# A change to a kernel

A Trainium2 kernel in Tile for eight cores. Each change is traced through the code before it is run; then its result is given, and at the end why.

## The inputs

From the reference program:

~~~python
D_MODEL = 1024
BATCH = 1
SEQ = 512
DEPTH = 1
A_HEADS = 8
A_HEAD_DIM = 64
A_WIDTH = A_HEADS * A_HEAD_DIM
MOBA_BLOCK = 256
MOBA_TOPK = 3
MOBA_QCHUNK = 32
ROPE_THETA = 10000.0
B_HEADS = 4
B_HEAD_DIM = 128
B_WIDTH = B_HEADS * B_HEAD_DIM
MLSTM_CHUNK = 64
CONV_WIDTH = 4
D_FF = ((8 * D_MODEL + 3 * 256 - 1) // (3 * 256)) * 256
NORM_EPS = 1e-6
IN_SIZES = [A_WIDTH, A_WIDTH, A_WIDTH,
            2 * B_WIDTH,
            B_WIDTH, B_WIDTH,
            B_HEADS, B_HEADS,
            D_MODEL, D_MODEL]
IN_WIDTH = sum(IN_SIZES)
IN_SPLITS = [int(s) for s in np.cumsum(IN_SIZES)[:-1]]
kernel_name = "moba_mlstm_gated_hybrid"
_drawn_inputs = setup_float32
def setup_float32(seed: int = 0) -> dict:
    key = jax.random.key(0)
    ks = jax.random.split(key, 16)
    nrm = jax.random.normal
    f32 = jnp.float32
    return {
        "x": nrm(ks[0], (BATCH, SEQ, D_MODEL), f32),
        "norm_mix_g": 1.0 + 0.02 * nrm(ks[1], (DEPTH, D_MODEL), f32),
        "w_in": nrm(ks[2], (DEPTH, D_MODEL, IN_WIDTH), f32) * D_MODEL ** -0.5,
        "conv_w": nrm(ks[3], (DEPTH, CONV_WIDTH, 2 * B_WIDTH), f32) * CONV_WIDTH ** -0.5,
        "b_igate": 0.1 * nrm(ks[4], (DEPTH, B_HEADS), f32),
        "b_fgate": jnp.linspace(3.0, 6.0, B_HEADS, dtype=f32)[None, :] + 0.1 * nrm(ks[5], (DEPTH, B_HEADS), f32),
        "mlstm_norm_g": 1.0 + 0.02 * nrm(ks[6], (DEPTH, B_WIDTH), f32),
        "w_proj_a": nrm(ks[7], (DEPTH, A_WIDTH, D_MODEL), f32) * A_WIDTH ** -0.5,
        "w_proj_b": nrm(ks[8], (DEPTH, B_WIDTH, D_MODEL), f32) * B_WIDTH ** -0.5,
        "w_out": nrm(ks[9], (DEPTH, D_MODEL, D_MODEL), f32) * D_MODEL ** -0.5,
        "norm_ffn_g": 1.0 + 0.02 * nrm(ks[10], (DEPTH, D_MODEL), f32),
        "w_gate_up": nrm(ks[11], (DEPTH, D_MODEL, 2 * D_FF), f32) * D_MODEL ** -0.5,
        "w_down": nrm(ks[12], (DEPTH, D_FF, D_MODEL), f32) * D_FF ** -0.5,
        "norm_final_g": 1.0 + 0.02 * nrm(ks[13], (D_MODEL,), f32),
    }
def setup_float32(seed=0):
    import zlib
    import numpy as np
    out = dict(_drawn_inputs(seed))
    spreads = {}
    factors = {'norm_mix_g': 4.548,
     'b_igate': 64.0,
     'mlstm_norm_g': 21.373,
     'norm_ffn_g': 4.1,
     'norm_final_g': 7.515}
    for name, (base, spread) in spreads.items():
        noise = np.random.default_rng([zlib.crc32(name.encode()), seed]).standard_normal(out[name].shape)
        drawn = base * np.exp(spread * noise) if base else spread * noise
        out[name] = __import__('jax').numpy.asarray(drawn.astype(out[name].dtype))
    for name, factor in factors.items():
        out[name] = (out[name] * factor).astype(out[name].dtype)
    return out
def setup_inputs():
    return {k: jnp.asarray(v).astype(jnp.bfloat16) for k, v in setup_float32(0).items()}
~~~

## The kernel

This version passes the check below.

~~~python
import ml_dtypes
import numpy as np
import concourse.bass as bass
from concourse import mybir
from concourse.libnrt import PhysicalAddress, get_dma_mask_from_physical, logical_to_physical_core_id
F32 = mybir.dt.float32
BF = mybir.dt.bfloat16
ACT = mybir.ActivationFunctionType
ALU = mybir.AluOpType
AX = mybir.AxisListType
EPS = 1e-6
GROUPS = [list(range(8))]
def input_shard_spec():
    r8 = ("core_a", "core_b", "hbm")
    r4 = ("core_a", "core_b")
    return {
        "b_igate": (None, r4),
        "b_fgate": (None, r4),
        "mlstm_norm_g": (None, r8),
        "w_down": (None, r8, None),
    }
def _tables():
    r = np.arange(128)
    half = 32
    inv = 10000.0 ** (-np.arange(half, dtype=np.float64) / half)
    ang = np.arange(512, dtype=np.float64)[None, :] * inv[r % 32][:, None]
    cos = np.cos(ang)
    sin = np.sin(ang) * np.where((r % 64) < 32, 1.0, -1.0)[:, None]
    swap = np.zeros((128, 128))
    swap[(r // 64) * 64 + (r + 32) % 64, r] = 1.0
    bf = np.concatenate([swap, cos, sin], axis=1)
    both16 = (r[:, None] % 16 == r[None, :] % 16).astype(np.float32)
    return bf.astype(ml_dtypes.bfloat16), both16
def kernel(tc, ins, outs):
    nc = tc.nc
    V, S, G, PE = nc.vector, nc.scalar, nc.gpsimd, nc.tensor
    tab_bf, tab_f = _tables()
    cbf_d = nc.inline_tensor(tab_bf, name="tab_bf")
    cf_d = nc.inline_tensor(tab_f, name="tab_f")
    ENG = mybir.EngineType
    with tc.sbuf_pool(name="sb", bufs=1) as sb, tc.sbuf_pool(name="tmp", bufs=3) as tmp, \
            tc.psum_pool(name="ps", bufs=1) as pp, \
            tc.manual_schedule(engines={ENG.PE, ENG.DVE, ENG.Activation, ENG.Pool, ENG.SP}):
        def tf(name, shape=(128, 512)):
            return tmp.tile(list(shape), F32, name=name, tag="f")
        def tl(name, shape, dt=BF):
            return sb.tile(shape, dt, name=name)
        def ps(bank, shape=(128, 512), dt=F32):
            return pp.tile(list(shape), dt, name=f"b{bank}", tag=f"b{bank}")
        Ya = tl("Ya", [64, 8, 64])
        Yb = tl("Yb", [64, 8, 64])
        Ys = tl("Ys", [64, 8, 1], F32)
        Gt = tl("Gt", [128, 8, 2, 64])
        Qk = tl("Qk", [128, 2, 512])
        Uf = [tl(f"Uf{c}", [128, 2, 8, 64]) for c in range(4)]
        R1 = tl("R1", [128, 4], F32)
        Acc = [tl(f"Acc{j}", [128, 8, 128]) for j in range(3)]
        Al = [tl(f"Al{h}", [128, 8, 64]) for h in range(2)]
        OutT = [tl(f"OutT{j}", [128, 1024]) for j in range(3)]
        Ol = [tl(f"Ol{h}", [128, 512]) for h in range(2)]
        x_sb = tl("x_sb", [128, 4, 1024])
        xv = ins["x"][0].rearrange("(j p) c -> p j c", p=128)
        gmr = tl("gmr", [8, 128])
        def ld(dst, src):
            nc.sync.dma_start(out=dst, in_=src)
        ld(gmr[:], ins["norm_mix_g"][0].rearrange("(k p) -> k p", p=128))
        for q in range(4):
            (nc.scalar if q % 2 == 0 else nc.sync).dma_start(out=x_sb[:, :, q * 256:(q + 1) * 256],
                                                             in_=xv[:, :, q * 256:(q + 1) * 256])
        S.preload_act_table_set("natural_log_exp_and_others")
        pid = nc.sync.partition_id()
        hd = pid // 2
        par = nc.tensor.partition_id() % 2
        W = ins["w_in"][0].rearrange("(k p) c -> p k c", p=128)
        w1 = tl("w1", [128, 8, 192])
        wif = tl("wif", [128, 8, 8])
        wqk = tl("wqk", [128, 8, 128])
        wq1 = tl("wq1", [128, 8, 128])
        wgg = tl("wgg", [128, 8, 256])
        half = (pid % 2) * 512 + hd * 128
        ld(wq1[:], W[:, :, bass.ds(half + 1536, 128)])
        cwr = tl("cwr", [4, 128])
        ld(cwr[:], ins["conv_w"][0][:, bass.ds(half, 128)])
        ld(wif[:], W[:, :, 3584:3592])
        ld(wqk[:, :, 0:64], W[:, :, bass.ds(pid * 64, 64)])
        ld(wqk[:, :, 64:128], W[:, :, bass.ds(pid * 64 + 512, 64)])
        cbf = tl("cbf", [128, 1152])
        ld(cbf[:], cbf_d[:])
        swap, cosT, sinT = cbf[:, 0:128], cbf[:, 128:640], cbf[:, 640:1152]
        ld(w1[:, :, 0:64], W[:, :, bass.ds(pid * 64 + 1024, 64)])
        ld(w1[:, :, 64:128], W[:, :, bass.ds(pid * 64 + 2560, 64)])
        ld(w1[:, :, 128:192], W[:, :, bass.ds(pid * 64 + 3072, 64)])
        ld(wgg[:], W[:, :, bass.ds(pid * 256 + 3592, 256)])
        wa = tl("wa", [128, 4, 1024])
        wb = tl("wb", [128, 4, 1024])
        wo = tl("wo", [128, 8, 1024])
        Wa = ins["w_proj_a"][0].rearrange("(k p) c -> p k c", p=128)
        Wb = ins["w_proj_b"][0].rearrange("(k p) c -> p k c", p=128)
        Wo = ins["w_out"][0].rearrange("(k p) c -> p k c", p=128)
        for k in range(0, 4, 2):
            ld(wb[:, k:k + 2], Wb[:, k:k + 2])
        xo = tl("xo", [128, 512])
        gl16 = tl("gl16", [128, 128])
        gll = tl("gll", [128, 2, 64])
        wg = tl("wg", [128, 8, 352])
        wu = tl("wu", [128, 8, 352])
        wd = tl("wd", [128, 3, 1024])
        WG = ins["w_gate_up"][0].rearrange("(k p) c -> p k c", p=128)
        def hold(*aps):
            for a in aps:
                G.memset(a, 0.0)
        def load_mid():
            hold(wa[0:1, 0:4, 0:1], wo[0:1, 0:6, 0:1])
            for k in range(0, 4, 2):
                ld(wa[:, k:k + 2], Wa[:, k:k + 2])
            for k in range(0, 6, 2):
                ld(wo[:, k:k + 2], Wo[:, k:k + 2])
            for h in range(2):
                for j in range(4):
                    ld(xo[h * 64 + j * 16:h * 64 + (j + 1) * 16, :],
                       ins["x"][0][bass.ds(pid * 16 + j * 128, 16), h * 512:(h + 1) * 512])
        def load_wo(k):
            hold(wo[0:1, k:k + 2, 0:1])
            ld(wo[:, k:k + 2], Wo[:, k:k + 2])
        def load_late():
            hold(wg[0:1, 0:8, 0:1], wu[0:1, 0:8, 0:1])
            for c in range(2):
                for w, o in ((wg, 0), (wu, 2816)):
                    for k in (2 * c, 2 * c + 4):
                        ld(w[:, k:k + 2], WG[:, k:k + 2, bass.ds(pid * 352 + o, 352)])
        def load_down():
            G.memset(wd[0:1, :, 0:1], 0.0)
            ld(wd[:, 0:2], ins["w_down"][0][0:256].rearrange("(k p) c -> p k c", p=128))
            ld(wd[0:96, 2], ins["w_down"][0][256:352])
        idb = tl("idb", [128, 128])
        G.memset(idb[:], 1.0)
        G.affine_select(out=idb[:], in_=idb[:], pattern=[[-1, 128]], compare_op=ALU.is_equal,
                        fill=0.0, base=0, channel_multiplier=1)
        ident = idb[:]
        wrm = tl("wrm", [128, 512])
        V.memset(wrm[:], 0.0)
        zer = tl("zer", [128, 512], F32)
        V.memset(zer[:], 0.0)
        onesf = tl("onesf", [128, 128], F32)
        V.memset(onesf[:], 1.0)
        zp = tl("zp", [128, 515])
        V.memset(zp[:, 0:3], 0.0)
        vab = tl("vab", [128, 4, 2, 65])
        V.memset(vab[:, :, 0, 64:65], 2.0)
        V.memset(vab[:, :, 1, 64:65], 1.0)
        vhd = nc.vector.partition_id() // 2
        gfr = tl("gfr", [8, 128])
        bif16 = tl("bif16", [128, 2])
        gml16 = tl("gml16", [128, 64])
        nc.gpsimd.dma_start(out=bif16[:, 0:1], in_=ins["b_igate"][0].partition_broadcast(128))
        nc.gpsimd.dma_start(out=bif16[:, 1:2], in_=ins["b_fgate"][0].partition_broadcast(128))
        G.dma_start(out=gfr[:], in_=ins["norm_ffn_g"][0].rearrange("(k p) -> k p", p=128))
        nc.gpsimd.dma_start(out=gml16[:], in_=ins["mlstm_norm_g"][0].partition_broadcast(128))
        epsc = tl("epsc", [128, 1], F32)
        G.memset(epsc[:], EPS)
        mhalf = tl("mhalf", [128, 4], F32)
        G.memset(mhalf[:], -0.5)
        identf = tl("identf", [128, 128], F32)
        G.tensor_copy(identf[:], idb[:])
        trif = tl("trif", [128, 128], F32)
        G.memset(trif[:], 1.0)
        G.affine_select(out=trif[:], in_=trif[:], pattern=[[1, 128]], compare_op=ALU.is_ge,
                        fill=0.0, base=0, channel_multiplier=-1)
        mask = tl("mask", [128, 128])
        G.memset(mask[:], 0.0)
        G.affine_select(out=mask[:], in_=mask[:], pattern=[[-1, 128]], compare_op=ALU.is_ge,
                        fill=-1e30, base=0, channel_multiplier=1)
        hts = [tl(f"ht{j}", [128, 384]) for j in range(4)]
        for h in hts:
            G.memset(h[:, 352:384], 0.0)
        bif = tl("bif", [128, 2], F32)
        G.tensor_copy(bif[:], bif16[:])
        gml = tl("gml", [128, 64], F32)
        G.tensor_scalar(gml[:], gml16[:], 0.5, None, op0=ALU.mult)
        gm = tl("gm", [128, 8], F32)
        cf16 = tl("cf16", [128, 128], F32)
        G.dma_start(out=cf16[:], in_=cf_d[:])
        with tc.collective(
            replica_groups=GROUPS,
            shared_outs=[t[:] for t in [Ya, Yb, Ys, Gt, Qk, R1] + Uf + Acc + Al + OutT + Ol],
            sems=21,
        ) as cc:
            s_ya, s_yb, s_q, s_r1 = cc.sems[:4]
            s_g, s_u, s_r, s_o = cc.sems[4:6], cc.sems[6:10], cc.sems[10:15], cc.sems[15:20]
            s_ys = cc.sems[20]
            def bcast(dst, src, sem, acq, **kw):
                n = cc.remote_dma_broadcast_einops(dst, src, remote_sem=sem, **kw)
                cc.wait_inc(sem, n, acquire=[acq])
            def a2a_rows(dst, src, sem):
                bcast(dst[:], src[:], sem, dst[:], rearrange="R (S p) j f -> S (j p) R f", sizes=dict(S=8, p=16))
            def warm(bank, n):
                wm = ps(bank)
                for _ in range(n):
                    PE.matmul(wm[:], ident, wrm[:], start=True, stop=True)
            warm(0, 4)
            gmp = ps(6, (128, 8), BF)
            PE.transpose(gmp[:], gmr[:], idb[0:8, 0:8])
            V.tensor_copy(gm[:], gmp[:])
            uT = tl("uT", [128, 8, 512])
            ssq = tl("ssq", [128, 2, 4], F32)
            junk = tl("junk", [128, 512])
            junk2 = tl("junk2", [128, 512])
            for k in range(8):
                tp = ps((k + 1) % 8, (128, 512), BF)
                for j in range(4):
                    PE.transpose(tp[:, j * 128:(j + 1) * 128], x_sb[:, j, k * 128:(k + 1) * 128], ident)
                V.tensor_scalar(uT[:, k], tp[:], gm[:, k:k + 1], None, op0=ALU.mult)
                if k % 4 == 3:
                    for j in range(4 if k == 3 else 2):
                        S.activation(junk[:], x_sb[:, j, (k // 4) * 512:(k // 4 + 1) * 512], ACT.Square,
                                     accum_out=ssq[:, k // 4, j:j + 1])
            for j in range(2, 4):
                V.scalar_tensor_tensor(junk2[:], x_sb[:, j, 512:1024], 1.0, x_sb[:, j, 512:1024],
                                       op0=ALU.mult, op1=ALU.mult, accum_out=ssq[:, 1, j:j + 1])
            warm(1, 2)
            sst = tl("sst", [128, 4], F32)
            V.tensor_tensor(sst[:], ssq[:, 0], ssq[:, 1], ALU.add)
            lnx = tl("lnx", [128, 4], F32)
            rs = tl("rs", [128, 4], F32)
            S.activation(lnx[:], sst[:], ACT.Ln, scale=1.0 / 1024, bias=epsc[:])
            S.activation(rs[:], lnx[:], ACT.Exp, scale=-0.5)
            rs05 = tl("rs05", [128, 4], F32)
            G.tensor_scalar(rs05[:], rs[:], 0.5, None, op0=ALU.mult)
            rs8 = tl("rs8", [128, 4], F32)
            G.tensor_scalar(rs8[:], rs[:], 0.125, None, op0=ALU.mult)
            def proj(w, z, ks=range(8)):
                for k in ks:
                    PE.matmul(z[:], w[:, k], uT[:, k], start=(k == 0), stop=(k == 7))
                return z
            zq1 = proj(wq1, ps(1))
            tp = ps(7, (128, 16), BF)
            PE.transpose(tp[:, 0:4], cwr[:], idb[0:4, 0:4])
            PE.transpose(tp[:, 8:16], gfr[:], idb[0:8, 0:8])
            cw = tl("cw", [128, 4])
            V.tensor_copy(cw[:], tp[:, 0:4])
            gf = tl("gf", [128, 8], F32)
            V.tensor_copy(gf[:], tp[:, 8:16])
            dg = tl("dg", [128, 4, 128])
            G.tensor_tensor(dg[:], ident.unsqueeze(1).to_broadcast([128, 4, 128]),
                            cw[:].unsqueeze(2).to_broadcast([128, 4, 128]), ALU.mult)
            zif = tl("zif", [128, 4, 2], F32)
            zip_ = ps(2, (128, 4, 8))
            for j in range(4):
                for k in range(8):
                    PE.matmul(zip_[:, j], uT[:, k, j * 128:(j + 1) * 128], wif[:, k], start=(k == 0), stop=(k == 7))
            rbp = ps(3)
            for j in range(4):
                PE.transpose(rbp[:, j * 128:(j + 1) * 128], rs[:, j:j + 1].to_broadcast([128, 128]), identf[:])
            V.tensor_tensor(zif[:],
                            zip_[:].rearrange("p j (a h) -> p j a h", a=2)[:, :, :, bass.ds(vhd, 1)]
                            .rearrange("p j a h -> p j (a h)"),
                            rs[:].unsqueeze(2).to_broadcast([128, 4, 2]), ALU.mult)
            xf = tl("xf", [128, 4], F32)
            V.tensor_scalar(xf[:], zif[:, :, 1], bif[:, 1:2], None, op0=ALU.add)
            nab = tl("nab", [128, 4], F32)
            V.scalar_tensor_tensor(nab[:], xf[:], -1.0, xf[:], op0=ALU.mult, op1=ALU.min)
            ef = tl("ef", [128, 4], F32)
            S.activation(ef[:], nab[:], ACT.Exp)
            rb = tl("rb", [128, 512], F32)
            l1 = tl("l1", [128, 4], F32)
            S.activation(l1[:], ef[:], ACT.Ln, bias=1.0)
            S.copy(rb[:], rbp[:])
            S.preload_act_table_set("exp_and_others")
            lf = tl("lf", [128, 4], F32)
            V.scalar_tensor_tensor(lf[:], xf[:], 0.0, l1[:], op0=ALU.min, op1=ALU.subtract)
            inc = tl("inc", [128, 4], F32)
            V.tensor_tensor_scan(inc[:], onesf[:, 0:4], lf[:], 0.0, op0=ALU.mult, op1=ALU.add)
            V.tensor_tensor(zp[:, 3:515], zq1[:], rb[:], ALU.mult)
            zqk = ps(2)
            proj(wqk, zqk, range(4))
            Fp = ps(7)
            PE.matmul(Fp[:, 0:4], trif[:], lf[:], start=True, stop=False)
            PE.matmul(Fp[:, 1:4], onesf[:], inc[:, 0:3], start=False, stop=True)
            proj(wqk, zqk, range(4, 8))
            Fs = tl("Fs", [128, 4], F32)
            V.tensor_copy(Fs[:], Fp[:, 0:4])
            aa = tl("aa", [128, 4], F32)
            V.scalar_tensor_tensor(aa[:], zif[:, :, 0], bif[:, 0:1], Fs[:], op0=ALU.add, op1=ALU.subtract)
            abp = ps(1)
            for j in range(4):
                PE.transpose(abp[:, j * 128:(j + 1) * 128], aa[:, j:j + 1].to_broadcast([128, 128]), identf[:])
            cv = ps(6)
            for t in range(4):
                PE.matmul(cv[:], dg[:, t], zp[:, t:t + 512], start=(t == 0), stop=(t == 3))
            ra = tl("ra", [128, 512])
            rbb = tl("rbb", [128, 512])
            V.tensor_tensor(ra[:], zqk[:], cosT, ALU.mult)
            V.tensor_tensor(rbb[:], zqk[:], sinT, ALU.mult)
            rp = ps(3)
            PE.matmul(rp[:], ident, ra[:], start=True, stop=False)
            PE.matmul(rp[:], swap, rbb[:], start=False, stop=True)
            g1s = [ps(4, (128, 2, 256)), ps(5, (128, 2, 256))]
            og = tl("og", [128, 4, 64], F32)
            def g1(j):
                for k in range(8):
                    PE.matmul(g1s[j // 2][:, j % 2, 0:192], uT[:, k, j * 128:(j + 1) * 128], w1[:, k],
                              start=(k == 0), stop=(k == 7))
            def vevac(b):
                for j in (2 * b, 2 * b + 1):
                    S.activation(vab[:, j, :, 0:64], g1s[b][:, j % 2, 0:128].rearrange("p (a d) -> p a d", a=2),
                                 ACT.Copy, scale=rs[:, j:j + 1])
                    S.activation(og[:, j], g1s[b][:, j % 2, 128:192], ACT.Tanh, scale=rs05[:, j:j + 1])
            Mb = tl("Mb", [128, 512], F32)
            V.tensor_tensor_scan(Mb[:], zer[:], abp[:], 0.0, op0=ALU.max, op1=ALU.max)
            qT = tl("qT", [64, 512])
            kT = tl("kT", [64, 512])
            th = tf("th")
            S.activation(th[:], cv[:], ACT.Tanh, scale=0.5)
            S.copy(qT[:], rp[0:64])
            V.scalar_tensor_tensor(Qk[:, 0], th[:], 1.0, cv[:], op0=ALU.add, op1=ALU.mult)
            V.tensor_tensor(kT[:], rp[64:128], rb[64:128], ALU.mult)
            g1(0)
            g1(1)
            Md = [tl(f"Md{j}", [128, 512 - 128 * j], F32) for j in range(4)]
            Wm = [tl(f"Wm{j}", [128, 512 - 128 * j], F32) for j in range(4)]
            dia = tl("dia", [128, 4, 128], F32)
            for j in range(4):
                n = 512 - 128 * j
                G.affine_select(out=Md[j][:], in_=Mb[:, 128 * j:], pattern=[[1, n]],
                                compare_op=ALU.is_ge, fill=1e30, base=0, channel_multiplier=-1)
                S.activation(Wm[j][:], Md[j][:], ACT.Exp, scale=-1.0, bias=aa[:, j:j + 1])
                if j == 0:
                    for arm in tc.SwitchCoreId([ENG.Pool]):
                        peer = logical_to_physical_core_id(arm.logical ^ 1, arm.node_id_4) % 128
                        dst = PhysicalAddress.from_phys(peer, node_id=arm.node_id_4)
                        cc.remote_dma(Qk[:, 1], Qk[:, 0], remote_sem=s_q, pid=dst.pnc, routing_id=dst.rid,
                                      dma_engine_mask=0xFFFF)
                    cc.wait_inc(s_q, 16, acquire=[Qk[:, 1]])
                    load_mid()
            G.affine_select(out=dia[:], in_=Mb[:].rearrange("p (j t) -> p j t", j=4), pattern=[[0, 4], [1, 128]],
                            compare_op=ALU.is_ge, fill=1e30, base=0, channel_multiplier=-1)
            nmx = tl("nmx", [128, 4], F32)
            sps = [ps(2), ps(6), ps(7), ps(1)]
            Ps = [tl(f"P{j}", [128, 128 * (j + 1)]) for j in range(4)]
            for j in range(4):
                n = (j + 1) * 128
                PE.matmul(sps[j][:, 0:n], qT[:, j * 128:n], kT[:, 0:n], start=True, stop=False)
                PE.matmul(sps[j][:, j * 128:n], ident, mask[:], start=False, stop=True)
                V.reduce_max(nmx[:, j:j + 1], sps[j][:, 0:n], axis=AX.X, negate=True)
                if j % 2:
                    V.tensor_tensor(nmx[:, j - 1:j + 1], nmx[:, j - 1:j + 1], rs8[:, j - 1:j + 1], ALU.mult)
                    for i in (j - 1, j):
                        S.activation(Ps[i][:], sps[i][:, 0:(i + 1) * 128], ACT.Exp, scale=rs8[:, i:i + 1],
                                     bias=nmx[:, i:i + 1])
                if j == 1:
                    vevac(0)
            G.tensor_scalar(og[:, 0:2], og[:, 0:2], 1.0, None, op0=ALU.add)
            G.tensor_tensor(og[:, 0:2], og[:, 0:2], gml[:].unsqueeze(1).to_broadcast([128, 2, 64]), ALU.mult)
            g1(2)
            csc = 0.25 * 128 ** -0.5
            Pm = []
            mp13 = ps(3)
            mps = [ps(0)[:], mp13[:, 0:384], sps[0][:, 128:384], mp13[:, 384:512]]
            for j in range(4):
                PE.matmul(mps[j], Qk[:, bass.ds(1 - par, 1), j * 128:(j + 1) * 128].rearrange("c o n -> c (o n)"),
                          Qk[:, bass.ds(par, 1), 128 * j:].rearrange("c o n -> c (o n)"), start=True, stop=True)
            g1(3)
            for j in (0, 1, 3, 2):
                p = tl(f"Pm{j}", [128, 512 - 128 * j])
                V.scalar_tensor_tensor(p[:], mps[j], csc, Wm[j][:], op0=ALU.mult, op1=ALU.mult)
                Pm.append(p)
            Pm = [Pm[0], Pm[1], Pm[3], Pm[2]]
            vevac(1)
            PT = tl("PT", [128, 4, 512])
            pt01 = ps(6, (128, 4, 128), BF)
            pts = [pt01[:, 0:1], pt01[:, 1:3], ps(7, (128, 4, 128), BF)[:, 0:3], ps(1, (128, 4, 128), BF)[:]]
            for j in range(4):
                for s in range(j + 1):
                    PE.transpose(pts[j][:, s], Ps[j][:, s * 128:(s + 1) * 128], ident)
            fm = tl("fm", [128, 4], F32)
            V.tensor_reduce(fm[:], dia[:], axis=AX.X, op=ALU.min)
            V.tensor_tensor(fm[:], fm[:], Fs[:], ALU.add)
            V.tensor_scalar(fm[:], fm[:], -85.0, None, op0=ALU.max)
            flo = tl("flo", [128, 4], F32)
            S.activation(flo[:], fm[:], ACT.Exp, scale=-1.0)
            for j in range(4):
                (V.tensor_copy if j < 3 else S.copy)(PT[:, 0:j + 1, j * 128:(j + 1) * 128], pts[j])
            V.scalar_tensor_tensor(og[:, 2:4], og[:, 2:4], 1.0, gml[:].unsqueeze(1).to_broadcast([128, 2, 64]),
                                   op0=ALU.add, op1=ALU.mult)
            np_ = ps(3, (128, 4, 128))
            for j in range(4):
                for s in range(j + 1):
                    PE.matmul(np_[:, j, 0:65], Pm[s][:, (j - s) * 128:(j - s + 1) * 128], vab[:, s, 1],
                              start=(s == 0), stop=(s == j))
            yp = ps(2, (128, 4, 128))
            for j in range(4):
                for s in range(j + 1):
                    PE.matmul(yp[:, j, 0:65], PT[:, s, j * 128:(j + 1) * 128], vab[:, s, 0],
                              start=(s == 0), stop=(s == j))
            wgs = [wgg[:, :, 0:128], wgg[:, :, 128:256]]
            zga = proj(wgs[0], ps(0))
            zgb = proj(wgs[1], ps(7))
            gts = [tl(f"gt{i}", [128, 8, 64]) for i in range(2)]
            def gate(i, z):
                zg = tf(f"zg{i}")
                V.tensor_tensor(zg[:], z[:], rb[:], ALU.mult)
                S.activation(gts[i][:].rearrange("c s (j p) -> c j s p", j=4),
                             zg[:].rearrange("c (j s p) -> c j s p", j=4, s=8), ACT.Tanh, scale=0.5)
                bcast(Gt[:, :, i], gts[i][:], s_g[i], Gt[:, :, i], rearrange="R c S f -> S c R f")
            den = tl("den", [128, 4, 1], F32)
            V.tensor_tensor(den[:], np_[:, :, 64:65], flo[:].unsqueeze(2), ALU.max)
            V.scalar_tensor_tensor(den[:], np_[:, :, 64:65], -1.0, den[:], op0=ALU.mult, op1=ALU.max)
            rd = tl("rd", [128, 4, 1], F32)
            V.reciprocal(rd[:], den[:])
            hb = tl("hb", [128, 4, 64], F32)
            V.tensor_tensor(hb[:], np_[:, :, 0:64], rd[:].to_broadcast([128, 4, 64]), ALU.mult)
            hsq = tl("hsq", [128, 4, 64], F32)
            S.activation(hsq[:], hb[:], ACT.Square, scale=2.0 * 128 ** -0.5)
            yb = tl("yb", [128, 4, 64])
            V.tensor_tensor(yb[:], hb[:], og[:], ALU.mult)
            a2a_rows(Yb, yb, s_yb)
            ry = tl("ry", [128, 4, 1], F32)
            V.reciprocal(ry[:], yp[:, :, 64:65])
            ya = tl("ya", [128, 4, 64])
            V.tensor_tensor(ya[:], yp[:, :, 0:64], ry[:].to_broadcast([128, 4, 64]), ALU.mult)
            a2a_rows(Ya, ya, s_ya)
            hss = tl("hss", [128, 4, 1], F32)
            V.reduce_sum(hss[:].rearrange("p j o -> p (j o)"), hsq[:], axis=AX.X)
            a2a_rows(Ys, hss, s_ys)
            load_wo(6)
            gate(0, zga)
            sqb = tl("sqb", [64, 4], F32)
            V.tensor_tensor(sqb[:], Ys[:, 0::2, 0], Ys[:, 1::2, 0], ALU.add)
            rsb_ = tl("rsb", [64, 4], F32)
            V.tensor_scalar(sqb[:], sqb[:], 4 * EPS, None, op0=ALU.add)
            G.tensor_tensor(rsb_[:], sqb[:], mhalf[0:64], ALU.pow)
            hps = [ps(4, (128, 256)), ps(5, (128, 256))]
            for b in range(2):
                PE.matmul(hps[b][:], ident, xo[:, b * 256:(b + 1) * 256], start=True, stop=False)
            def tr64(bank, src, name):
                t = ps(bank, (128, 4, 64), BF)
                for f in range(4):
                    PE.transpose(t[:, f], src(f), idb[0:64, 0:64])
                d = tl(name, [128, 4, 64])
                V.tensor_copy(d[:], t[:])
                return d
            def mz(w, yT, banks):
                zs = []
                for hf in range(2):
                    z = ps(banks[hf], (128, 4, 64))
                    for c in range(4):
                        cc_ = 4 * hf + c
                        for k in range(4):
                            PE.matmul(z[:, c], w[:, k, cc_ * 128:(cc_ + 1) * 128], yT[:, k],
                                      start=(k == 0), stop=(k == 3))
                    zs.append(z)
                return zs
            yaT = tr64(6, lambda f: Ya[:, 2 * f:2 * f + 2].rearrange("t r d -> t (r d)"), "yaT")
            za2 = mz(wa, yaT, (0, 1))
            gate(1, zgb)
            load_late()
            ybn = tl("ybn", [64, 4, 2, 64])
            for h in range(4):
                if h < 3:
                    V.tensor_scalar(ybn[:, h], Yb[:, 2 * h:2 * h + 2], rsb_[:, h:h + 1], None, op0=ALU.mult)
                else:
                    S.activation(ybn[:, h], Yb[:, 2 * h:2 * h + 2], ACT.Copy, scale=rsb_[:, h:h + 1])
            S.preload_act_table_set("silu_and_others")
            ybT = tr64(6, lambda f: ybn[:, f].rearrange("t e d -> t (e d)"), "ybT")
            zb2 = mz(wb, ybT, (7, 3))
            ma = tl("ma", [128, 8, 64])
            mb = tl("mb", [128, 8, 64])
            for hf in range(2):
                V.scalar_tensor_tensor(mb[:, 4 * hf:4 * hf + 4],
                                       Gt[:, 2 * hf:2 * hf + 2].rearrange("c r i t -> c (r i) t"), 1.0, za2[hf][:],
                                       op0=ALU.add, op1=ALU.mult)
            for hf in range(2):
                V.scalar_tensor_tensor(ma[:, 4 * hf:4 * hf + 4],
                                       Gt[:, 4 + 2 * hf:6 + 2 * hf].rearrange("c r i t -> c (r i) t"), 1.0,
                                       zb2[hf][:], op0=ALU.add, op1=ALU.mult)
                V.tensor_tensor(ma[:, 4 * hf:4 * hf + 4], ma[:, 4 * hf:4 * hf + 4],
                                mb[:, 4 * hf:4 * hf + 4], ALU.add)
            for kh in range(2):
                for b in range(2):
                    for k in range(4 * kh, 4 * kh + 4):
                        for h in range(2):
                            PE.matmul(hps[b][h * 64:(h + 1) * 64], ma[:, k],
                                      wo[:, k, h * 512 + b * 256:h * 512 + (b + 1) * 256],
                                      start=False, stop=(k == 7))
            h1b = tl("h1b", [128, 512])
            sq1 = tl("sq1", [128, 2], F32)
            us = [tl(f"us{c}", [128, 2, 64]) for c in range(4)]
            for b in range(2):
                (V.tensor_copy, S.copy)[b](h1b[:, b * 256:(b + 1) * 256], hps[b][:])
            for b in range(2):
                S.activation(junk[:, 0:256], hps[b][:], ACT.Square, accum_out=sq1[:, b:b + 1])
                up = ps((6, 0)[b], (128, 2, 2, 64))
                for i in range(2):
                    c = 2 * b + i
                    PE.matmul(up[:, i].rearrange("p h t -> p (h t)"), h1b[:, c * 128:(c + 1) * 128], ident,
                              start=True, stop=True)
                for i in range(2):
                    c = 2 * b + i
                    V.tensor_tensor(us[c][:].rearrange("f h (p j) -> f h j p", j=4),
                                    up[:, i].rearrange("f h (j p) -> f h j p", j=4),
                                    gf[:, c:c + 5:4].unsqueeze(2).unsqueeze(3).to_broadcast([128, 2, 4, 16]),
                                    ALU.mult)
                    bcast(Uf[c][:], us[c][:], s_u[c], Uf[c][:], repeat="R c h f -> S c h R f")
            h1 = tl("h1", [128, 512], F32)
            for b in range(2):
                S.copy(h1[:, b * 256:(b + 1) * 256], hps[b][:])
            r1 = tl("r1", [64, 1], F32)
            m1 = tl("m1", [64, 1], F32)
            h1r = tl("h1r", [128, 4, 128], F32)
            ss2 = tl("ss2", [128, 1], F32)
            ss3 = tl("ss3", [64, 1], F32)
            V.tensor_tensor(ss2[:], sq1[:, 0:1], sq1[:, 1:2], ALU.add)
            V.tensor_copy(ss3[:], ss2[64:128])
            V.tensor_tensor(m1[:], ss2[0:64], ss3[:], ALU.add)
            V.tensor_scalar(m1[:], m1[:], 1.0 / 1024, EPS, op0=ALU.mult, op1=ALU.add)
            G.tensor_tensor(r1[:], m1[:], mhalf[0:64, 0:1], ALU.pow)
            bcast(R1[:].unsqueeze(2), r1[:], s_r1, R1[:], repeat="R (j p) f -> S (R p) j f", sizes=dict(j=4))
            load_down()
            for j in range(3):
                for h in range(2):
                    for q in range(4):
                        ld(h1r[h * 64 + q * 16:h * 64 + (q + 1) * 16, j],
                           h1[h * 64 + j * 16:h * 64 + (j + 1) * 16, q * 128:(q + 1) * 128])
            for q in range(8):
                ld(gl16[q * 16:(q + 1) * 16], ins["norm_final_g"][q * 128:(q + 1) * 128].partition_broadcast(16))
            for q in range(8):
                for h in range(2):
                    G.dma_start(out=h1r[q * 16:(q + 1) * 16, 3, h * 64:(h + 1) * 64],
                                in_=h1[h * 64 + 48:h * 64 + 64, q * 64:(q + 1) * 64])
            for q in range(8):
                G.dma_start(out=gll[q * 16:(q + 1) * 16],
                            in_=ins["norm_final_g"].rearrange("(h q f) -> q h f", h=2, q=8)[q]
                            .partition_broadcast(16))
            warm(2, 4)
            zs = {}
            def gate_up(j, c):
                for i, w in ((0, wg), (1, wu)):
                    for h in range(2):
                        PE.matmul(zs[j][i][:], Uf[c][:, h].rearrange("f r (p j) -> f j (r p)", j=4)[:, j], w[:, c + 4 * h],
                                  start=(c == 0 and h == 0), stop=(c == 3 and h == 1))
            def glu(j):
                sg = tf(f"sg{j}", (128, 352))
                S.activation(sg[:], zs[j][0][:], ACT.Silu, scale=R1[:, j:j + 1])
                V.scalar_tensor_tensor(hts[j][:, 0:352], zs[j][1][:], R1[:, j:j + 1], sg[:],
                                       op0=ALU.mult, op1=ALU.mult)
            hT = {}
            def transp(j, bank):
                t = ps(bank, (128, 3, 128), BF)
                for c in range(3):
                    PE.transpose(t[:, c], hts[j][:, c * 128:(c + 1) * 128], ident)
                hT[j] = tl(f"hT{j}", [128, 3, 128])
                V.tensor_copy(hT[j][:], t[:])
            sizes = [128, 128, 96]
            parts = [tl(f"part{j}", [128, 8, 128]) for j in range(3)]
            pl = [tl(f"pl{h}", [128, 512]) for h in range(2)]
            def down(j, c0, n, bank):
                z = ps(bank, (128, n))
                for c in range(3):
                    m = sizes[c]
                    PE.matmul(z[:], hT[j][0:m, c], wd[0:m, c, c0:c0 + n], start=(c == 0), stop=(c == 2))
                return z
            def send(j, h, z):
                (S.copy if h == 0 else V.tensor_copy)(
                    parts[j][:, 4 * h:4 * h + 4].rearrange("p q n -> p (q n)"), z[:])
                if h:
                    a2a_rows(Acc[j], parts[j], s_r[j])
            def send_last(h):
                a2a_rows(Al[h], pl[h][:].rearrange("p (q f) -> p q f", q=8), s_r[3 + h])
            h2s, sqs = {}, {}
            def fin1(j, bank):
                fp = ps(bank, (128, 128))
                for r in range(8):
                    PE.matmul(fp[:], ident, Acc[j][:, r], start=(r == 0), stop=(r == 7))
                h2s[j] = tl(f"h2{j}", [128, 128], F32)
                V.tensor_tensor(h2s[j][:], fp[:], h1r[:, j], ALU.add)
                sqs[j] = tl(f"sq2{j}", [128, 1], F32)
                sq2(j)
            def fin1l(bank):
                fp = ps(bank, (128, 128))
                for h in range(2):
                    for r in range(8):
                        PE.matmul(fp[:, h * 64:(h + 1) * 64], ident, Al[h][:, r], start=(r == 0), stop=(r == 7))
                h2s[3] = tl("h23", [128, 128], F32)
                V.tensor_tensor(h2s[3][:], fp[:], h1r[:, 3], ALU.add)
                sqs[3] = tl("sq23", [128, 1], F32)
                sq2(3)
            def fin1p(j):
                a4 = tl(f"a4{j}", [128, 4, 128], F32)
                a2 = tl(f"a2{j}", [128, 2, 128], F32)
                h2s[j] = tl(f"h2{j}", [128, 128], F32)
                G.tensor_tensor(a4[:], Acc[j][:, 0:4], Acc[j][:, 4:8], ALU.add)
                G.tensor_tensor(a2[:], a4[:, 0:2], a4[:, 2:4], ALU.add)
                G.tensor_tensor(h2s[j][:], a2[:, 0], a2[:, 1], ALU.add)
                G.tensor_tensor(h2s[j][:], h2s[j][:], h1r[:, j], ALU.add)
                sqs[j] = tl(f"sq2{j}", [128, 1], F32)
            def sq2(j):
                S.activation(junk[:, 0:128], h2s[j][:], ACT.Square, accum_out=sqs[j][:])
            def fin2(j, bank):
                p = ps(bank, (128, 1))
                PE.matmul(p[:], cf16, sqs[j][:], start=True, stop=True)
                r2 = tl(f"r2{j}", [128, 1], F32)
                S.activation(r2[:], p[:], ACT.Abs_reciprocal_sqrt, scale=1.0 / 1024, bias=epsc[:])
                ob = tl(f"ob{j}", [128, 128])
                gl = gl16[:] if j < 3 else gll[:].rearrange("p h f -> p (h f)")
                V.scalar_tensor_tensor(ob[:], h2s[j][:], r2[:], gl, op0=ALU.mult, op1=ALU.mult)
                for h in ((0,) if j < 3 else (0, 1)):
                    o = OutT[j] if j < 3 else Ol[h]
                    src = ob[:] if j < 3 else ob[:, h * 64:(h + 1) * 64]
                    bcast(o[:].rearrange("p (q n) -> p q n", q=8), src, s_o[j + h], o[:],
                          repeat="R (q p) n -> S (R p) q n", sizes=dict(q=8))
                for h in ((0,) if j < 3 else (0, 1)):
                    o = OutT[j] if j < 3 else Ol[h]
                    w = 1024 if j < 3 else 512
                    ld(outs[0][0, j * 128:(j + 1) * 128, h * w:(h + 1) * w], o[:])
            def pair(a, b):
                return ps(a, (128, 352)), ps(b, (128, 352))
            zs[0], zs[1] = pair(1, 2), pair(3, 7)
            for c in range(4):
                gate_up(0, c)
                gate_up(1, c)
            glu(0)
            glu(1)
            zs[2] = pair(6, 0)
            for c in range(3):
                gate_up(2, c)
            transp(0, 4)
            transp(1, 5)
            gate_up(2, 3)
            glu(2)
            d = [down(0, 0, 512, 1), down(0, 512, 512, 2)]
            for h in range(2):
                send(0, h, d[h])
            d = [down(1, 0, 512, 3), down(1, 512, 512, 7)]
            for h in range(2):
                send(1, h, d[h])
            zs[3] = pair(4, 5)
            for c in range(2):
                gate_up(3, c)
            transp(2, 6)
            for c in range(2, 4):
                gate_up(3, c)
            glu(3)
            fin1p(0)
            d20 = down(2, 0, 512, 0)
            fin1(1, 2)
            transp(3, 6)
            sq2(0)
            send(2, 0, d20)
            S.preload_act_table_set("abs_reciprocal_sqrt_and_small")
            send(2, 1, down(2, 512, 512, 1))
            fin2(0, 7)
            z = down(3, 0, 512, 4)
            S.copy(pl[0][:], z[:])
            send_last(0)
            fin2(1, 7)
            z = [down(3, 512, 256, 3), down(3, 768, 256, 5)]
            S.copy(pl[1][:, 0:256], z[0][:])
            V.tensor_copy(pl[1][:, 256:512], z[1][:])
            send_last(1)
            fin1(2, 0)
            fin2(2, 6)
            fin1l(1)
            fin2(3, 6)
~~~

## The check

Each version is built for the chip and then run in the instruction-level simulator with its race detector on. The run must end, and the outputs must be finite and agree with the reference within bounds. A version can fail by a data race, a semaphore race, a deadlock, NaN or inf, wrong values, a read of memory that it has not written, or a refusal by the build. The simulator fills memory that was never written with NaN and refuses most reads of bytes that still belong to an earlier tile. Tile gives a tile its slot at its first write; tiles of one tag take their slots in the order in which the code first writes them, while other ready work may be reordered; a deadlock over slots is found when the kernel is built.

## Change 1, to the kernel above

~~~diff
--- before.py
+++ after.py
@@ -110,15 +110,15 @@
             for a in aps:
                 G.memset(a, 0.0)
         def load_mid():
-            hold(wa[0:1, 0:4, 0:1], wo[0:1, 0:6, 0:1])
+            hold(wa[0:1, 0:4, 0:1], xo[0:1, 0:1], wo[0:1, 0:6, 0:1])
             for k in range(0, 4, 2):
                 ld(wa[:, k:k + 2], Wa[:, k:k + 2])
-            for k in range(0, 6, 2):
-                ld(wo[:, k:k + 2], Wo[:, k:k + 2])
             for h in range(2):
                 for j in range(4):
                     ld(xo[h * 64 + j * 16:h * 64 + (j + 1) * 16, :],
                        ins["x"][0][bass.ds(pid * 16 + j * 128, 16), h * 512:(h + 1) * 512])
+            for k in range(0, 6, 2):
+                ld(wo[:, k:k + 2], Wo[:, k:k + 2])
         def load_wo(k):
             hold(wo[0:1, k:k + 2, 0:1])
             ld(wo[:, k:k + 2], Wo[:, k:k + 2])
@@ -334,6 +334,13 @@
                     load_mid()
             G.affine_select(out=dia[:], in_=Mb[:].rearrange("p (j t) -> p j t", j=4), pattern=[[0, 4], [1, 128]],
                             compare_op=ALU.is_ge, fill=1e30, base=0, channel_multiplier=-1)
+            w = 64
+            while w:
+                G.tensor_tensor(dia[:, :, 0:w], dia[:, :, 0:w], dia[:, :, w:2 * w], ALU.min)
+                w //= 2
+            fm = tl("fm", [128, 4], F32)
+            G.tensor_tensor(fm[:], dia[:, :, 0], Fs[:], ALU.add)
+            G.tensor_scalar(fm[:], fm[:], -85.0, None, op0=ALU.max)
             nmx = tl("nmx", [128, 4], F32)
             sps = [ps(2), ps(6), ps(7), ps(1)]
             Ps = [tl(f"P{j}", [128, 128 * (j + 1)]) for j in range(4)]
@@ -365,23 +372,19 @@
                 V.scalar_tensor_tensor(p[:], mps[j], csc, Wm[j][:], op0=ALU.mult, op1=ALU.mult)
                 Pm.append(p)
             Pm = [Pm[0], Pm[1], Pm[3], Pm[2]]
+            flo = tl("flo", [128, 4], F32)
+            S.activation(flo[:], fm[:], ACT.Exp, scale=-1.0)
             vevac(1)
+            G.tensor_scalar(og[:, 2:4], og[:, 2:4], 1.0, None, op0=ALU.add)
+            G.tensor_tensor(og[:, 2:4], og[:, 2:4], gml[:].unsqueeze(1).to_broadcast([128, 2, 64]), ALU.mult)
             PT = tl("PT", [128, 4, 512])
             pt01 = ps(6, (128, 4, 128), BF)
             pts = [pt01[:, 0:1], pt01[:, 1:3], ps(7, (128, 4, 128), BF)[:, 0:3], ps(1, (128, 4, 128), BF)[:]]
             for j in range(4):
                 for s in range(j + 1):
                     PE.transpose(pts[j][:, s], Ps[j][:, s * 128:(s + 1) * 128], ident)
-            fm = tl("fm", [128, 4], F32)
-            V.tensor_reduce(fm[:], dia[:], axis=AX.X, op=ALU.min)
-            V.tensor_tensor(fm[:], fm[:], Fs[:], ALU.add)
-            V.tensor_scalar(fm[:], fm[:], -85.0, None, op0=ALU.max)
-            flo = tl("flo", [128, 4], F32)
-            S.activation(flo[:], fm[:], ACT.Exp, scale=-1.0)
             for j in range(4):
                 (V.tensor_copy if j < 3 else S.copy)(PT[:, 0:j + 1, j * 128:(j + 1) * 128], pts[j])
-            V.scalar_tensor_tensor(og[:, 2:4], og[:, 2:4], 1.0, gml[:].unsqueeze(1).to_broadcast([128, 2, 64]),
-                                   op0=ALU.add, op1=ALU.mult)
             np_ = ps(3, (128, 4, 128))
             for j in range(4):
                 for s in range(j + 1):
@@ -429,9 +432,6 @@
             rsb_ = tl("rsb", [64, 4], F32)
             V.tensor_scalar(sqb[:], sqb[:], 4 * EPS, None, op0=ALU.add)
             G.tensor_tensor(rsb_[:], sqb[:], mhalf[0:64], ALU.pow)
-            hps = [ps(4, (128, 256)), ps(5, (128, 256))]
-            for b in range(2):
-                PE.matmul(hps[b][:], ident, xo[:, b * 256:(b + 1) * 256], start=True, stop=False)
             def tr64(bank, src, name):
                 t = ps(bank, (128, 4, 64), BF)
                 for f in range(4):
@@ -452,6 +452,10 @@
                 return zs
             yaT = tr64(6, lambda f: Ya[:, 2 * f:2 * f + 2].rearrange("t r d -> t (r d)"), "yaT")
             za2 = mz(wa, yaT, (0, 1))
+            hps = [ps(4, (128, 256)), ps(5, (128, 256))]
+            for b in range(2):
+                PE.matmul(hps[b][:], ident, xo[:, b * 256:(b + 1) * 256], start=True, stop=False)
+            warm(2, 1)
             gate(1, zgb)
             load_late()
             ybn = tl("ybn", [64, 4, 2, 64])
@@ -475,6 +479,7 @@
                                        zb2[hf][:], op0=ALU.add, op1=ALU.mult)
                 V.tensor_tensor(ma[:, 4 * hf:4 * hf + 4], ma[:, 4 * hf:4 * hf + 4],
                                 mb[:, 4 * hf:4 * hf + 4], ALU.add)
+            warm(2, 1)
             for kh in range(2):
                 for b in range(2):
                     for k in range(4 * kh, 4 * kh + 4):
@@ -521,8 +526,9 @@
                     for q in range(4):
                         ld(h1r[h * 64 + q * 16:h * 64 + (q + 1) * 16, j],
                            h1[h * 64 + j * 16:h * 64 + (j + 1) * 16, q * 128:(q + 1) * 128])
-            for q in range(8):
-                ld(gl16[q * 16:(q + 1) * 16], ins["norm_final_g"][q * 128:(q + 1) * 128].partition_broadcast(16))
+                if j == 0:
+                    for q in range(8):
+                        ld(gl16[q * 16:(q + 1) * 16], ins["norm_final_g"][q * 128:(q + 1) * 128].partition_broadcast(16))
             for q in range(8):
                 for h in range(2):
                     G.dma_start(out=h1r[q * 16:(q + 1) * 16, 3, h * 64:(h + 1) * 64],
@@ -599,7 +605,11 @@
                 p = ps(bank, (128, 1))
                 PE.matmul(p[:], cf16, sqs[j][:], start=True, stop=True)
                 r2 = tl(f"r2{j}", [128, 1], F32)
-                S.activation(r2[:], p[:], ACT.Abs_reciprocal_sqrt, scale=1.0 / 1024, bias=epsc[:])
+                if j < 2:
+                    V.tensor_scalar(sqs[j][:], p[:], 1.0 / 1024, EPS, op0=ALU.mult, op1=ALU.add)
+                    G.tensor_tensor(r2[:], sqs[j][:], mhalf[:, 0:1], ALU.pow)
+                else:
+                    S.activation(r2[:], p[:], ACT.Abs_reciprocal_sqrt, scale=1.0 / 1024, bias=epsc[:])
                 ob = tl(f"ob{j}", [128, 128])
                 gl = gl16[:] if j < 3 else gll[:].rearrange("p h f -> p (h f)")
                 V.scalar_tensor_tensor(ob[:], h2s[j][:], r2[:], gl, op0=ALU.mult, op1=ALU.mult)
@@ -642,22 +652,22 @@
             glu(3)
             fin1p(0)
             d20 = down(2, 0, 512, 0)
+            sq2(0)
             fin1(1, 2)
             transp(3, 6)
-            sq2(0)
             send(2, 0, d20)
-            S.preload_act_table_set("abs_reciprocal_sqrt_and_small")
             send(2, 1, down(2, 512, 512, 1))
             fin2(0, 7)
             z = down(3, 0, 512, 4)
             S.copy(pl[0][:], z[:])
             send_last(0)
-            fin2(1, 7)
+            fin2(1, 6)
             z = [down(3, 512, 256, 3), down(3, 768, 256, 5)]
             S.copy(pl[1][:, 0:256], z[0][:])
+            S.preload_act_table_set("abs_reciprocal_sqrt_and_small")
             V.tensor_copy(pl[1][:, 256:512], z[1][:])
             send_last(1)
             fin1(2, 0)
-            fin2(2, 6)
+            fin2(2, 7)
             fin1l(1)
             fin2(3, 6)
~~~

### Trace

1. The hunks in order.
 - `load_mid`: `hold` also writes `xo[0:1, 0:1]`; the `xo` loads now precede the `wo` loads on SP.
 - After `dia`: a Pool tree of `ALU.min` over `dia`, then `fm` on Pool.
 - `flo` moves ahead of `vevac(1)`; the `og[:, 2:4]` work goes to two Pool ops; the Vector versions go.
 - `hps` (banks 4, 5) moves behind `za2`; `warm(2, 1)` is added twice (bank 2).
 - `gl16` loads move inside the `h1r` loop at `j == 0`.
 - `fin2` for j < 2 uses Vector plus Pool `pow` instead of the ACT table.
 - Tail: `sq2(0)` earlier, the table preload later, banks of `fin2(1)` and `fin2(2)` exchanged to 6 and 7.

2. `xo`. The memset writes one bf16 element at partition 0. The load for h=0, j=0 covers `xo[0:16]` and so overwrites that zero after it. The eight loads cover 0-15, 16-31, 32-47, 48-63 and then 64-127, so every row `hps` reads is written. Could a zero remain at `[0,0]`? The overlap makes the load depend on the memset, and Tile tracks the write-after-write. `wo[:, 0:6]` is still loaded by the same three pieces and `load_wo(6)` fills k=6,7.

3. The tree. `w` runs 64, 32, 16, 8, 4, 2, 1 and then 0 ends the loop. First trip: out `dia[:, :, 0:64]`, inputs 0:64 and 64:128. Trip w=8: 0:8 with 8:16, where 8:16 was last written at w=16 (0:16). Last trip: 0:1 with 1:2. Output coincides exactly with the first input and is disjoint from the second, so column 0 holds the minimum of all 128. The Trainium skill warns that consecutive Pool instructions are no barrier between Q7 cores when one reads partitions another core wrote. Here each core reads only its own partitions, and Tile adds dependency waits on the same tile in any case.
 Operands are fp32 in SBUF, legal for Pool. `dia` comes from the Pool `affine_select` just above; the 1e30 fill stays finite.

4. `fm` on Pool: `dia[:, :, 0]` is [128,4] and `Fs` is [128,4], written by Vector before `aa`. Then the -85 clamp. The value is that of the removed reduce, add and max. `fm` and `flo` are each defined once. The kernel-level name `w` is shadowed by parameters or locals in `proj`, `mz`, `load_late`, `gate_up` and `fin2`, so nothing captures it.

5. Does the new order form a cycle between Pool and ScalarE? Pool: `Md` 0-3, `dia`, tree, `fm`, `og[:, 0:2]`, `og[:, 2:4]`. ScalarE: `Wm` 0-3, `Ps` 0-1, `vevac(0)`, `Ps` 2-3, `flo`, `vevac(1)`. `flo` needs `fm`, whose Pool predecessors need `Mb`, `Fs` and the peer's `Qk`. The peer sends at its own j=0. `og[:, 0:2]` needs `vevac(0)`, `og[:, 2:4]` needs `vevac(1)`; both stand after things Pool has already supplied. No edge leads back. The first consumer after them on Pool is the `yb` send, which needs Vector's `yb`, which needs `og`, already issued on Pool.

6. `og[:, 2:4]`: add 1.0, then times `gml` broadcast to [128,2,64]. That equals the removed `(og + 1) * gml`. `og` is fp32 SBUF; `vevac(1)` writes j=2,3 first. `hb * og` reads all four quarters later, ordered by Tile. `flo` uses Exp under `exp_and_others`, preloaded earlier and not yet replaced.

7. `hps`. Banks 4 and 5 held `g1s`, read last by `vevac(1)`. Between its start=True matmul and the accumulating `wo` matmuls, PE writes bank 2 (warm), 6 (`ybT`), 7 and 3 (`zb2`). Does anything clear its bits? The Trainium skill says first_mm clears the whole bank over the written quadrants, and only that bank. Banks 4 and 5 receive nothing else until those matmuls, so the residual `xo` survives in all 128 partitions × 256 columns.

8. `warm(2, 1)`. Bank 2 last held `yp`, read by Vector in `ry` and `ya`. The first warm comes after `yaT`, which needs `Ya`, sent from `ya`, so the release has no cycle. The second reuses its own finished tile; `warm(2, 4)` and `zs[0]` follow in code order on tag b2. `ident` and `wrm` were written at the start.

9. `gl16`: eight loads of 16 rows cover 128 partitions, issued once at j=0, ahead of `h1r` for j=1,2. `q` is rebound by each loop. The first read is `fin2(0)`, ordered on the tile. `h1r` pieces are unchanged.

10. `fin2`, j=0 and 1. PE reads `sqs[j]` into `p`; Vector reads `p` (one PSUM input) and writes `sqs[j]` as p/1024 + 1e-6. Is overwriting the matmul's operand a race? Vector needs `p`, so that matmul is complete. Pool then raises [128,1] to `mhalf[:, 0:1]` = -0.5, both in SBUF. The result equals the reciprocal square root the ACT form gave. Vector reads `r2` as a scalar after Pool.

11. Tail waits. `sq2(0)` makes ScalarE wait for Pool's `fin1p(0)`, which needs `Acc[0]` from sends 0 and 1 placed earlier on every core. Pool's `pow` for j=0 sits after the send of part 2, whose copies by ScalarE and Vector follow `sq2(0)`, `sq2(1)`, Vector's parts of `fin1(1)` and `transp(3)`, and PE work. Nothing there waits for `fin2(0)`. The same holds for `fin2(1)`, after `send_last(0)`, which needs only the copy of `pl[0]`.

12. Tail tables and banks. Square and Copy run under the silu set until the preload; the Trainium skill lists cheap functions as filler in every set. Only `fin2(2)` and `fin2(3)` use `Abs_reciprocal_sqrt`, both after the moved preload. Bank 6: `transp(3)` read by the `hT[3]` copy, then `fin2(1)`, read by Vector, then `fin2(3)`. Bank 7: `send(1)` drains it, then `fin2(0)`, then `fin2(2)`. Every occupant has its reader before the next writer, with no circular wait.

13. Weighing. No step left a fault. The riskiest new accesses are the in-place Pool tree, closed by partition-local operands and Tile's dependencies on `dia`, and the overwrite of `sqs[j]`, closed by `p` depending on the matmul that read it. The forecast is that the version passes.

Verdict before the run: it passes the check (chance of passing: 89 in 100).

### Result

The version was refused by the build.

~~~text
AssertionError: tensor_tensor on nc.gpsimd: min with in0 dt.float32, in1 dt.float32 and out dt.float32 has no Pool-engine datapath: with a floating-point out the Pool engine runs only pow, or add, subtract and mult on floating-point inputs (neuron-cc: NCC_IBIR766 "the Pool engine only supports pow/add/subtract/mult for float TensorTensor", or NCC_IXCG966 / NCC_IXCG083 when in0 is a 32- or 64-bit integer); use nc.vector.tensor_tensor
~~~

## Trying a fix

The message refuses a `tensor_tensor` on `nc.gpsimd` with `min`, both inputs and the output float32: for a floating-point output Pool runs only pow, add, subtract and mult. The change's `while w:` loop issues exactly that, seven times, for `w` = 64 down to 1, on the fp32 tile `dia`. Trace step 3 took fp32 in SBUF as enough and never tested the operation. The other Pool `tensor_tensor` calls printed use add, mult or pow; the -85 clamp is a `tensor_scalar`, a form the message does not name. A repair can put the minimum of each 128-column row of `dia` into `fm` on another engine. One Vector `tensor_reduce`, the form that the passing kernel used, does it. Placed where the tree stood, it keeps the early `fm`, the Pool add and clamp, and the moved `flo`.

~~~diff
--- before.py
+++ after.py
@@ -335,10 +335,7 @@
             G.affine_select(out=dia[:], in_=Mb[:].rearrange("p (j t) -> p j t", j=4), pattern=[[0, 4], [1, 128]],
                             compare_op=ALU.is_ge, fill=1e30, base=0, channel_multiplier=-1)
-            w = 64
-            while w:
-                G.tensor_tensor(dia[:, :, 0:w], dia[:, :, 0:w], dia[:, :, w:2 * w], ALU.min)
-                w //= 2
             fm = tl("fm", [128, 4], F32)
-            G.tensor_tensor(fm[:], dia[:, :, 0], Fs[:], ALU.add)
+            V.tensor_reduce(fm[:], dia[:], axis=AX.X, op=ALU.min)
+            G.tensor_tensor(fm[:], fm[:], Fs[:], ALU.add)
             G.tensor_scalar(fm[:], fm[:], -85.0, None, op0=ALU.max)
             nmx = tl("nmx", [128, 4], F32)
~~~

No Pool `min` remains, and the reduce is a form already accepted. Vector now waits for Pool's `dia` before the score maxima; Pool's work up to `dia` needs nothing from the reduce or from what follows it on Vector, so no cycle arises. The build stopped at the first of the seven, so later changes are untested: Pool's `max` in `tensor_scalar`, the later `hps` and the `fin2` rewrite. Their orders and values hold on reading, which leaves passing likely. Chance of passing: 85 in 100.

The patched version passed the check.

The run confirms that replacing the Pool tree lets the build finish, and that Pool's `max` in `tensor_scalar` is accepted; the patched version was not run on a chip. The patch cures the fault. It gives up the minimum on Pool, and Vector waits for `dia` before the score maxima. The reduce could also stand after the `Pm` loop, before `flo`, with Pool's add and clamp behind it; no run tested that order. The other hunks passed together; no run tested one alone.

## Why change 1 failed

The deciding rule comes from the build's message: what Pool may run in a `tensor_tensor` with a floating-point out depends on the ALU operation as well as on the dtypes. Before the change these lines were protected because the minimum over `dia` was a Vector `tensor_reduce`, and Pool's part ended with the `affine_select` that fills the tile.

On a chip. The build refuses this version, so no program exists and nothing reaches a chip.

The trace in hindsight. Step 3 went wrong. It checked overlap, trip count and cores, then said "Operands are fp32 in SBUF, legal for Pool", which tests dtype and memory but not the operation.

The printed code gave a warning. The passing kernel kept its floating-point minima and maxima on Vector, among them the removed `V.tensor_reduce(fm[:], dia[:], axis=AX.X, op=ALU.min)` and the `ALU.max` that makes `den`. The change moved such an operation to Pool for the first time. That is a reason to look up the operation rather than proof of a refusal: step 4's `ALU.max` is a Pool `tensor_scalar` with a constant, and the patched version keeps that line and passes.

Step 13 called the tree closed by locality and dependencies, which do not bear on the refusal.

Step 5 has a false detail: it counts the peer's `Qk` among what Pool needs before `fm`. `cc.wait_inc(s_q, 16, acquire=[Qk[:, 1]])` only declares a count and holds no engine; the count holds back this core's later accesses to `Qk[:, 1]`, and none of Pool's work before `fm`. Of `Qk`, Pool's own send needs only the local `Qk[:, 0]`. The step's conclusion, that there is no cycle, stands, and the patched version also ran to its end with the minimum on Vector.

To carry over. When an operation moves from Vector to Pool, check the ALU operation together with the input and output dtypes: by the message, a Pool `tensor_tensor` with a floating-point out takes only pow, or add, subtract and mult on floating-point inputs, so `min` is refused.
